# A change to a kernel

A Trainium2 kernel in Tile. Each change is traced through the code before it is run; then its result is given, and at the end why.

## The inputs

From the reference program:

~~~python
D_MODEL = 1024
BATCH = 1
SEQ = 512
DEPTH = 1
CHUNK = 64
N_META = 16
Q_BLOCK = 128
HEAD_DIM = 64
ROPE_DIM = HEAD_DIM // 4
ROPE_THETA = 500000.0
SB_HEADS = 8
DSA_HEADS = 8
KV_LATENT = 128
NOPE_DIM = HEAD_DIM - ROPE_DIM
IDX_HEADS = 8
IDX_DIM = 64
TOPK_MAX = 256
N_GROUPS = 4
EXP_PER_GROUP = 8
N_EXPERTS = N_GROUPS * EXP_PER_GROUP
TOP_E = 2
D_EXPERT = 512
EXPERT_BLOCK = 128
NORM_EPS = 1e-6
SB_W = SB_HEADS * HEAD_DIM
DSA_W = DSA_HEADS * HEAD_DIM
SPLITS = (SB_W, SB_W, SB_W, DSA_W, KV_LATENT, ROPE_DIM, IDX_HEADS * IDX_DIM, IDX_DIM, IDX_HEADS, D_MODEL, D_MODEL)
IN_WIDTH = 3 * SB_W + DSA_W + KV_LATENT + ROPE_DIM + IDX_HEADS * IDX_DIM + IDX_DIM + IDX_HEADS + 2 * D_MODEL
kernel_name = "hybrid_sb_dsa_hmoe_meta"
_drawn_inputs = setup_inputs
def setup_inputs(seed: int = 0) -> dict:
    key = jax.random.key(seed)
    ks = jax.random.split(key, 20)
    f32 = jnp.float32
    nrm = lambda k, shape, s: jax.random.normal(k, shape, f32) * s
    return {
        "x": nrm(ks[0], (BATCH, SEQ, D_MODEL), 1.0),
        "meta_tokens": nrm(ks[1], (N_META, D_MODEL), 1.0),
        "norm_mix_g": 1.0 + nrm(ks[2], (DEPTH, D_MODEL), 0.02),
        "w_in": nrm(ks[3], (DEPTH, D_MODEL, IN_WIDTH), D_MODEL ** -0.5),
        "w_uk": nrm(ks[4], (DEPTH, DSA_HEADS, KV_LATENT, NOPE_DIM), KV_LATENT ** -0.5),
        "w_uv": nrm(ks[5], (DEPTH, DSA_HEADS, KV_LATENT, HEAD_DIM), KV_LATENT ** -0.5),
        "w_up_a": nrm(ks[6], (DEPTH, SB_W, D_MODEL), SB_W ** -0.5),
        "w_up_b": nrm(ks[7], (DEPTH, DSA_W, D_MODEL), DSA_W ** -0.5),
        "w_o": nrm(ks[8], (DEPTH, D_MODEL, D_MODEL), D_MODEL ** -0.5),
        "norm_ffn_g": 1.0 + nrm(ks[9], (DEPTH, D_MODEL), 0.02),
        "w_group": nrm(ks[10], (DEPTH, D_MODEL, N_GROUPS), D_MODEL ** -0.5),
        "b_group": nrm(ks[11], (DEPTH, N_GROUPS), 0.01),
        "w_router": nrm(ks[12], (DEPTH, D_MODEL, N_EXPERTS), D_MODEL ** -0.5),
        "b_router": nrm(ks[13], (DEPTH, N_EXPERTS), 0.01),
        "w1": nrm(ks[14], (DEPTH, N_EXPERTS, D_MODEL, D_EXPERT), D_MODEL ** -0.5),
        "w3": nrm(ks[15], (DEPTH, N_EXPERTS, D_MODEL, D_EXPERT), D_MODEL ** -0.5),
        "w2": nrm(ks[16], (DEPTH, N_EXPERTS, D_EXPERT, D_MODEL), D_EXPERT ** -0.5),
        "norm_final_g": 1.0 + nrm(ks[17], (D_MODEL,), 0.02),
    }
def setup_inputs(seed=0):
    import zlib
    import numpy as np
    out = dict(_drawn_inputs(seed))
    spreads = {}
    factors = {'b_group': 3.206, 'b_router': 3.251, 'norm_final_g': 2.873}
    for name, (base, spread) in spreads.items():
        noise = np.random.default_rng([zlib.crc32(name.encode()), seed]).standard_normal(out[name].shape)
        drawn = base * np.exp(spread * noise) if base else spread * noise
        out[name] = __import__('jax').numpy.asarray(drawn.astype(out[name].dtype))
    for name, factor in factors.items():
        out[name] = (out[name] * factor).astype(out[name].dtype)
    return out
~~~

## The kernel

This version passes the check below. Parts that the changes do not touch are left out, as marked.

~~~python
from contextlib import ExitStack
import numpy as np
import concourse.bass as bass
import concourse.tile as tile
from concourse import mybir
from concourse._compat import with_exitstack
F32 = mybir.dt.float32
F32R = mybir.dt.float32r
F16 = mybir.dt.float16
BF16 = mybir.dt.bfloat16
I32 = mybir.dt.int32
U32 = mybir.dt.uint32
AF = mybir.ActivationFunctionType
ALU = mybir.AluOpType
AX = mybir.AxisListType
D = 1024
T = 512
NM = 16
NK = T + NM
NB = 4
NHEAD = 8
HD = 64
NE = 32
DE = 512
EPS = 1e-6
NEG = -1e30
SLOT = 4224
CAP = 64
MAX_OV = 16
O_QA, O_KA, O_VA, O_QB, O_CKV, O_QI, O_KI, O_GA, O_GB = 0, 512, 1024, 1536, 2048, 2192, 2704, 2776, 3800
C_ID, C_I128, C_COS, C_SIN, C_TOK, C_THR, C_TOKB, C_ONCE = 0, 128, 256, 296, 336, 344, 352, 360
C_MASK, C_ROPE, C_N = 360, 488, 616
# ... lines 33 to 54 left out
def halves(n):
    return [(0, n)] if n <= 512 else [(0, n // 2), (n // 2, n)]
GATES_A = [4, 4, 4, 4]
TOPK = [(3,), (2,), (1, 0), ()]
FAR = NE // 2 - 1
LEAD = 5
class Body:
    def __init__(self, ctx, tc, aps):
# ... lines 63 to 65 left out
        self.cp = ent(tc.tile_pool(name="cp", bufs=1))
        self.big = ent(tc.tile_pool(name="big", bufs=1))
        self.sm = ent(tc.tile_pool(name="sm", bufs=2))
        self.ps = ent(tc.tile_pool(name="ps", bufs=1, space=bass.MemoryType.PSUM))
        self.dr = ent(tc.tile_pool(name="dr", bufs=1, space=bass.MemoryType.DRAM))
        self.n = 0
        self.loads = []
        self.issued = []
        self.taken = 0
        self.how = []
        self.pre = []
        self.la = 0
        self.ahead = 4
        self.low = None
    def nm(self, s):
        self.n += 1
        return f"{s}{self.n}"
    def R(self, shape, dt=F32, s="r"):
        return self.big.tile(shape, dt, name=self.nm(s), tag="R", bufs=self.NR)
    def W(self, shape, dt=F32R, s="w"):
        return self.big.tile(shape, dt, name=self.nm(s), tag="W", bufs=self.NW)
    def P(self, shape, dt=F32, s="p"):
        return self.big.tile(shape, dt, name=self.nm(s), tag="P", bufs=self.NP)
    def A(self, shape, dt=F32, s="a"):
        return self.big.tile(shape, dt, name=self.nm(s), tag="A", bufs=self.NA)
    def H(self, shape, dt=F32, s="h"):
        return self.big.tile(shape, dt, name=self.nm(s), tag="H", bufs=self.NH)
    NR, NW, NP, NA, NH = 24, 11, 5, 4, 8
    def mm(self):
        return self.ps.tile([128, 512], F32, name=self.nm("mm"), tag="mm", bufs=5)
    def tr(self):
        return self.ps.tile([128, 512], F32, name=self.nm("tr"), tag="tr", bufs=2)
    def av(self):
        return self.ps.tile([128, 512], F32, name=self.nm("av"), tag="av", bufs=1)
    def S(self, shape, dt=F32, s="s", bufs=2, tag=None):
        return self.sm.tile(shape, dt, name=self.nm(s), tag=tag or s, bufs=bufs)
    def C(self, shape, dt=F32, s="c"):
        return self.cp.tile(shape, dt, name=self.nm(s), tag=self.nm(s), bufs=1)
    def queue(self, shape, *pieces, how=None, tile=None):
        self.loads.append((shape, pieces, tile or self.R))
        self.how.append(how or {})
    def run_ahead(self, n=None):
        want = min(len(self.loads), self.taken + (self.ahead if n is None else n))
        while len(self.issued) < want:
            shape, pieces, tile = self.loads[len(self.issued)]
            t = tile(shape, F32, "raw")
            for dst, src in pieces:
                self.nc.sync.dma_start(dst(t), src)
            self.issued.append(t)
    def take(self):
        self.run_ahead(max(self.ahead, 1))
        t = self.issued[self.taken]
        self.issued[self.taken] = None
        self.taken += 1
        self.run_ahead()
        return t
    def one(self):
        return self.pull(1)[0]
    def pull(self, k):
        while len(self.pre) < k + self.la and self.taken < len(self.loads):
            how = self.how[self.taken]
            raw = self.take()
            self.pre.append(raw if how == "raw" else self.split(raw, **how))
        r, self.pre = self.pre[:k], self.pre[k:]
        return r
    def lead(self, k=1):
        for _ in range(k):
            while self.taken < len(self.loads) and self.how[self.taken] == "raw":
                self.pre.append([self.take()])
            hi = None
            if self.taken < len(self.loads):
                raw = self.take()
                hi = self.W([128] + list(raw.shape[1:]))
                self.nc.scalar.activation(hi, raw, AF.Copy)
            self.lower()
            if hi is not None:
                self.low = raw, [hi]
                self.pre.append(self.low[1])
    def lower(self):
        if self.low:
            raw, parts = self.low
            lo = self.W([128] + list(raw.shape[1:]))
            self.nc.vector.tensor_tensor(lo, raw, parts[0].bitcast(F32), ALU.subtract)
            parts.append(lo)
            self.low = None
    def next(self):
        if not self.pre:
            self.lead()
        parts = self.pre.pop(0)
        if self.low and self.low[1] is parts:
            self.lower()
        return parts
    def split(self, raw, n=None, eng=None):
        nc = self.nc
        hi, lo = [self.W([128] + list(raw.shape[1:])) for _ in range(2)]
        r, h, l = (raw, hi, lo) if n is None else [t[:, :, :n] for t in (raw, hi, lo)]
        nc.scalar.activation(h, r, AF.Copy)
        (eng or nc.vector).tensor_tensor(l, r, h.bitcast(F32), ALU.subtract)
        return hi, lo
    def pair_split(self, hi, lo, src, scale=None):
        if scale is None:
            self.nc.scalar.activation(hi, src, AF.Copy)
            return self.nc.vector.tensor_tensor(lo, src, hi.bitcast(F32), ALU.subtract)
        else:
            self.nc.scalar.activation(hi, src, AF.Copy, scale=scale)
            self.nc.vector.scalar_tensor_tensor(lo, src, scale, hi.bitcast(F32), op0=ALU.mult, op1=ALU.subtract)
    def setup(self):
        nc, a = self.nc, self.a
# ... lines 174 to 177 left out
        self.idt = cs[:, C_ID:C_ID + 128]
        self.idb = self.C([128, 128], BF16, "idb")
        nc.vector.tensor_copy(self.idb, self.idt)
        once = self.H([128, C_N - C_ONCE], F32, "once")
        nc.scalar.dma_start(once, a["consts"][:, C_ONCE:C_N])
# ... lines 183 to 190 left out
        self.gat = [self.dr.tile([128, 8, 512], F32, name=f"gate{i}", tag=f"gate{i}") for i in range(2)]
        self.u2d = self.dr.tile([T, D], F32, name="u2d", tag="u2d")
        self.y2d = self.dr.tile([2 * T, D], F32, name="y2d", tag="y2d")
        win = a["w_in"].rearrange("(c p) n -> p c n", p=128)
        def unit(*cols, eng=None):
            for kh in range(2):
                pc, at = [], 0
                for c0, n in cols:
                    pc.append((lambda t, at=at, n=n: t[:, :, at:at + n],
                               win[:, 4 * kh:4 * kh + 4, c0:c0 + n]))
                    at += n
                self.queue([128, 4, 256], *pc, how=dict(n=at) if at < 256 else dict(eng=eng))
        def unit128(c0):
            self.queue([128, 8, 128], (lambda t: t, win[:, :, c0:c0 + 128]), how=dict(eng=nc.gpsimd) if c0 >= O_GA else None)
# ... lines 205 to 213 left out
        def gates(k):
            nonlocal n
            for i in range(n, n + k):
                unit128((O_GA if i < 8 else O_GB) + 128 * (i % 8))
            n += k
        def ups(w):
            v = a[w].rearrange("(c p) n -> p c n", p=128)
            for nh in range(2):
                for kp in range(2):
                    self.queue([128, 2, 512], (lambda t: t, v[:, 2 * kp:2 * kp + 2, 512 * nh:512 * nh + 512]))
                yield
# ... lines 225 to 243 left out
        self.expert_at = len(self.loads)
        pcs = [self.expert_pieces(a["w1"][e], a["w3"][e], a["w2"][e], i == NE - 1) for i, e in enumerate(self.experts())]
        order = []
        for e in range(NE):
            last = iter(pcs[e - 1][8:] if e > 0 else [])
            for g, (piece, c) in enumerate(zip(pcs[e][:8], self.spread(e))):
                order.append(piece)
                order += [next(last) for _ in range(c)]
        order += pcs[NE - 1][8:]
        for i, (shape, src, how) in enumerate(order):
            self.queue(shape, (lambda t: t, src), how=how, tile=self.P if 8 <= i < 8 + self.NP else None)
    def experts(self):
        return [i // 2 + 16 * (i % 2) for i in range(NE)]
    def spread(self, e):
        if e == 0:
            return [0] * 8
        return [0, 0, 1, 0, 1, 0, 1, 1] if e < NE - 1 else [0, 0, 0, 0, 0, 0, 0, 4]
    def expert_pieces(self, w1, w3, w2, cols=False):
        r = []
        for w in (w1, w3):
            v = w.rearrange("(p c) f -> p c f", p=128)
            for g in range(4):
                r.append(([128, 2, 512], v[:, 2 * g:2 * g + 2, :], None))
        v = w2.rearrange("(p c) f -> p c f", p=128)
        for g in range(4):
            if cols:
                n, c = divmod(g, 2)
                r.append(([128, 2, 512], v[:, 2 * c:2 * c + 2, 512 * n:512 * n + 512], "raw"))
            else:
                r.append(([128, 1, 1024], v[:, g:g + 1, :], "raw"))
        return r
    def rstd(self, x, rows=128):
        nc = self.nc
        junk = self.A([128, D], F32, "junk")
        ss = self.S([128, 1], F32, "ss")
        nc.scalar.activation(junk[:rows], x, AF.Square, accum_out=ss[:rows])
        ms = self.S([128, 1], F32, "ms")
        nc.vector.tensor_scalar(ms[:rows], ss[:rows], 1.0 / D, EPS, op0=ALU.mult, op1=ALU.add)
        rs = self.S([128, 1], F32, "rs")
        nc.gpsimd.tensor_tensor(rs[:rows], ms[:rows], self.nhalf[:rows], ALU.pow)
        return rs
    def warm(self):
        nc = self.nc
        z = self.H([128, 512], BF16, "zero")
        nc.vector.memset(z, 0.0)
        p = self.mm()
        for i in range(10):
            nc.tensor.matmul(p, z[:, 0:128], z, start=True, stop=True)
    def stage_u(self):
        nc, a = self.nc, self.a
# ... lines 294 to 302 left out
        for b in range(NB):
            t = self.R([128, D], F32, "x")
            nc.sync.dma_start(t, a["x"][128 * b:128 * b + 128])
            xs.append(t)
            self.run_ahead(1 if b < 2 else 0)
        self.run_ahead()
# ... lines 309 to 314 left out
        for b in range(NB + 1):
            x, rows = (xs[b], 128) if b < NB else (xm, NM)
            rs = self.rstd(x[:rows], rows)
            c0 = NM + 128 * b if b < NB else 0
            nc.vector.tensor_scalar(x[:rows], x[:rows], rs[:rows, 0:1], None, op0=ALU.mult)
            for q in range(2):
                p = self.tr()
# ... lines 322 to 334 left out
    def ust(self, c, b):
        if b < NB:
            cols = slice(NM + 128 * b, NM + 128 * b + 128)
            return self.uH[c // 2][:, c % 2, cols], self.uL[c // 2][:, c % 2, cols]
        return self.umH[:, c, :], self.umL[:, c, :]
    def proj_nat(self, blocks, n, evac):
        nc = self.nc
        w = self.pull(2)
        for i, b in enumerate(blocks):
            if i % 2 == 0:
                pt = self.mm()
            o = pt[:, 256 * (i % 2):256 * (i % 2) + n]
            for c in range(8):
                hi, lo = w[c // 4]
                sh, sl = self.ust(c, b)
                for k, (s, m) in enumerate(((sh, hi), (sh, lo), (sl, hi))):
                    nc.tensor.matmul(o, s, m[:, c % 4, :n], start=(c == 0 and k == 0), stop=(c == 7 and k == 2))
            evac(b, o)
    def proj_t(self, evac, keys=False):
        nc = self.nc
        hi, lo = self.pull(1)[0]
        for x0, x1 in [(0, 264), (264, 528)] if keys else [(NM, NK)]:
            p = self.mm()
            for c in range(8):
                uh, ul = self.uH[c // 2][:, c % 2, x0:x1], self.uL[c // 2][:, c % 2, x0:x1]
                for k, (s, m) in enumerate(((hi, uh), (hi, ul), (lo, uh))):
                    nc.tensor.matmul(p[:, :x1 - x0], s[:, c, :], m, start=(c == 0 and k == 0), stop=(c == 7 and k == 2))
            evac(x0, x1, p[:, :x1 - x0])
    def rope(self, o1, o2, x1, x2, cos, sin, shape):
# ... lines 364 to 376 left out
    def cossin(self, b0, nb):
        r = []
        for c in (C_COS, C_SIN):
            r.append(self.cs[:, c + 8 * b0:c + 8 * (b0 + nb)].rearrange("p (b f) -> p b f", b=nb))
        return r
    def stage_c(self):
# ... lines 383 to 386 left out
        def evac(b, p):
            nc.scalar.activation(cn[:, b, :] if b < NB else cm[:, 0, :], p, AF.Copy)
        self.proj_nat(list(range(5)), 216, evac)
        nc.vector.tensor_copy(self.wi, cn[:, :, 208:216])
        xt = self.P([128, 4, 2, 128], F32, "xt")
# ... lines 392 to 424 left out
    def nat_q(self):
        nc = self.nc
        t = [self.P([128, 2, 512], F32, "nat") for _ in range(2)]
        for u in range(2):
            self.proj_nat(list(range(4)), 256, lambda b, p: nc.scalar.activation(
                t[b // 2][:, b % 2, 256 * u:256 * u + 256], p, AF.Copy))
        for i in range(2):
# ... lines 432 to 437 left out
    def q_pair_from_nat(self, t, g, scale):
        p = self.tr()
        for b in range(4):
            self.nc.tensor.transpose(p[:, 128 * b:128 * b + 128], t[b // 2][:, b % 2, 128 * g:128 * g + 128], self.idt)
        return self.q_pair(p, scale)
    def q_pair(self, p, scale):
        q = self.P([128, 2, 512], F32R, "Q")
        nc = self.nc
        for i, (s, d) in enumerate(((slice(0, 64), slice(64, 128)), (slice(64, 128), slice(0, 64)))):
            nc.scalar.activation(q[s, i], p[s], AF.Copy, scale=scale)
            nc.vector.scalar_tensor_tensor(q[d, i], p[s], scale, q[s, i].bitcast(F32), op0=ALU.mult, op1=ALU.subtract)
        return q
# ... lines 450 to 463 left out
    OFF = [0, 144, 416, 816]
    def stage_scores(self):
        nc = self.nc
        self.sc = self.cp.tile([128, 1344], F32, name="score", tag="score", bufs=1)
# ... lines 468 to 504 left out
    def v_tiles(self):
        v = [self.R([128, 8, 128], F32R, "V") for _ in range(4)]
        vm = self.R([128, 8, 128], F32R, "VM")
        self.nc.gpsimd.memset(vm.bitcast(F32), 0.0)
        return v, vm
    def v_put(self, v, vm, b, p, h0, nh):
        src = p.rearrange("p (h f) -> p h f", h=nh)
        if b < NB:
            self.pair_split(v[b][:, h0:h0 + nh, 0:64], v[b][:, h0:h0 + nh, 64:128], src)
        else:
            for par in range(2):
                rows = slice(64 * par, 64 * par + 64)
                t = vm[rows, h0:h0 + nh, :].rearrange("p (g r) f -> p g r f", r=2)[:, :, par, :]
                s = src[rows].rearrange("p (g r) f -> p g r f", r=2)[:, :, par, :]
                self.pair_split(t[:, :, 0:64], t[:, :, 64:128], s)
# ... lines 520 to 557 left out
    def gate_unit(self):
        u = self.gate_n
        self.gate_n += 1
        nc = self.nc
        def evac(x0, x1, p):
            s = self.H([128, 512], F32, "gst")
            nc.scalar.activation(s, p, AF.Copy)
            nc.scalar.dma_start(self.gat[u // 8][:, u % 8, :], s)
        self.proj_t(evac)
    def a_values(self):
        v, vm = self.v_tiles()
        for u in range(2):
            self.proj_nat(list(range(5)), 256, lambda b, p: self.v_put(v, vm, b, p, 4 * u, 4))
        self.va = v, vm
        self.ya = []
# ... lines 573 to 577 left out
        def evk(x0, x1, p):
            for i in range(2):
                s = slice(64 * i, 64 * i + 64)
                for d in (s, slice(64 - 64 * i, 128 - 64 * i)):
                    nc.scalar.activation(hl[i][d, 0, x0:x1], p[s], AF.Copy)
                for d in (s, slice(64 - 64 * i, 128 - 64 * i)):
                    nc.vector.tensor_tensor(hl[i][d, 1, x0:x1], p[s], hl[i][s, 0, x0:x1].bitcast(F32), ALU.subtract)
        self.proj_t(evk, keys=True)
        return qs[0], hl
    WID = [NM + 128 * (j + 1) for j in range(4)]
    PLACE = {3: (0, 0), 2: (1, 0), 1: (2, 0), 0: (2, 544)}
    LEN = [1056, 800, 832]
    def view(self, t, j):
        k, o = self.PLACE[j]
        return t[k][:, o:o + 2 * self.WID[j]].rearrange("p (i n) -> p i n", i=2)
# ... lines 593 to 639 left out
    def b_keys(self):
        nc, a = self.nc, self.a
        uk = self.A([128, 8, 128], F32, "uk")
        nc.gpsimd.memset(uk, 0.0)
        for r in range(2):
            nc.scalar.dma_start(uk[:, :, 64 * r + 16:64 * r + 64], a["w_uk"].rearrange("h c n -> c h n"))
        self.uk = self.R([128, 8, 128], F32R, "ukH"), self.R([128, 8, 128], F32R, "ukL")
        self.pair_split(self.uk[0], self.uk[1], uk)
    def b_weights(self, nat, g):
# ... lines 649 to 652 left out
        for i in range(2):
            h = 2 * g + i
            hl = self.R([128, 2, NK], F32R, "HL")
            for x0, x1 in halves(NK):
# ... lines 657 to 661 left out
                self.pair_split(hl[:, 0, x0:x1], hl[:, 1, x0:x1], p)
            hls.append(hl)
        tl = [self.R([128, 1056], F32, "L") for _ in range(3)]
        for i in range(2):
# ... lines 666 to 684 left out
    def gate_load(self, br):
        gt = []
        for q in range(4):
            t = self.R([128, 2, 512], F32, "gate")
            self.nc.scalar.dma_start(t, self.gat[br][:, 2 * q:2 * q + 2, :])
            gt.append(t)
        for t in gt:
            self.nc.scalar.activation(t, t, AF.Tanh, scale=0.5)
        return gt
    def up_half(self, br, nh):
        nc = self.nc
        if br == 1 and nh == 0:
            self.zH, self.zL = [], []
        y = self.yb if br else self.ya
        w = self.pull(2)
        for d in range(4):
            dd = 4 * nh + d
            p = self.mm()
            for c in range(4):
                hi, lo = w[c // 2]
                wh, wl = hi[:, c % 2, 128 * d:128 * d + 128], lo[:, c % 2, 128 * d:128 * d + 128]
                for k, (s, m) in enumerate(((wh, 0), (wh, 1), (wl, 0))):
                    nc.tensor.matmul(p, s, y[c][:, m, :], start=(c == 0 and k == 0), stop=(c == 3 and k == 2))
            g = self.gt[br][dd // 2][:, dd % 2, :]
            nc.vector.scalar_tensor_tensor(g, g, 1.0, p, op0=ALU.add, op1=ALU.mult)
            if br == 1:
                o = self.gt[0][dd // 2][:, dd % 2, :]
                nc.gpsimd.tensor_tensor(o, o, g, ALU.add)
                if dd % 2 == 0:
                    self.zH.append(self.R([128, 2, 512], F32R, "zH"))
                    self.zL.append(self.R([128, 2, 512], F32R, "zL"))
                self.pair_split(self.zH[dd // 2][:, dd % 2, :], self.zL[dd // 2][:, dd % 2, :], o, 0.5)
    def stage_o(self):
        nc, a = self.nc, self.a
        self.h = []
        for b in range(NB):
            t = self.R([128, D], F32, "h")
            nc.scalar.dma_start(t, a["x"][128 * b:128 * b + 128])
            self.h.append(t)
        self.route_setup()
        self.ss = self.C([128, NB, 2], F32, "ss2")
        self.rs = self.C([128, NB], F32, "rs")
        self.X = [self.A([128, D], F32, "X") for _ in range(2)]
        for x in self.X:
            nc.gpsimd.memset(x, 0.0)
        for nh in range(2):
            w = self.pull(4)
            for b in range(NB):
                p = self.mm()
                for c in range(8):
                    hi, lo = w[c // 2]
                    sh, sl = self.zH[c // 2][:, c % 2, 128 * b:128 * b + 128], self.zL[c // 2][:, c % 2, 128 * b:128 * b + 128]
                    for k, (s, m) in enumerate(((sh, hi), (sh, lo), (sl, hi))):
                        nc.tensor.matmul(p, s, m[:, c % 2, :], start=(c == 0 and k == 0), stop=(c == 7 and k == 2))
                o = self.h[b][:, 512 * nh:512 * nh + 512]
                nc.vector.tensor_tensor(o, p, o, ALU.add)
# ... lines 741 to 744 left out
    def route_setup(self):
# ... lines 746 to 756 left out
        self.rt = self.cp.tile([128, 1344], F32, name="route", tag="score", bufs=1)
# ... lines 758 to 764 left out
        self.lm = self.rt[:, 416:544].rearrange("p (b e) -> p b e", b=NB)
        self.io512 = self.rt[:, 772:1284]
        for b in range(NB):
            nc.gpsimd.tensor_scalar(self.io512[:, 128 * b:128 * b + 128], cs[:, C_I128:C_I128 + 128],
                                    128.0 * b + 1.0, None, op0=ALU.add)
        self.br = self.rt[:, 736:772]
        nc.scalar.dma_start(self.br[:, 0:4], a["b_group"].partition_broadcast(128))
        nc.scalar.dma_start(self.br[:, 4:36], a["b_router"].partition_broadcast(128))
    def router_half(self, b, nh, h):
# ... lines 774 to 778 left out
        junk = self.A([128, 512], F32, "junk")
        nc.scalar.activation(junk, h, AF.Square, accum_out=self.ss[:, b, nh:nh + 1])
        p = self.tr()
        for i in range(4):
# ... lines 783 to 791 left out
        ms = self.S([128, 1], F32, "ms2")
        nc.vector.tensor_tensor(ms, self.ss[:, b, 0:1], self.ss[:, b, 1:2], ALU.add)
        nc.vector.tensor_scalar(ms, ms, 1.0 / D, EPS, op0=ALU.mult, op1=ALU.add)
        rs = self.rs[:, b:b + 1]
        nc.gpsimd.tensor_tensor(rs, ms, self.nhalf, ALU.pow)
        nc.vector.tensor_tensor(self.lgs[:, b, :], lp, self.lgs[:, b, :], ALU.add)
        nc.vector.scalar_tensor_tensor(self.lg[:, b, :], self.lgs[:, b, :], rs, self.br, op0=ALU.mult, op1=ALU.add)
    def choose(self):
        nc, cs = self.nc, self.cs
# ... lines 801 to 830 left out
        for b in range(NB):
            o = pp[:, 32 * b:32 * b + 32]
            nc.tensor.matmul(o, self.trib, self.os[:, b, :], start=True, stop=(b == 0))
            for bb in range(b):
                nc.tensor.matmul(o, self.onesb, self.os[:, bb, :], start=False, stop=(bb == b - 1))
        nc.vector.scalar_tensor_tensor(self.val, pp[:, 0:128].rearrange("p (b e) -> p b e", b=NB), 1.0, self.os,
                                       op0=ALU.add, op1=ALU.mult)
    def columns(self):
        nc = self.nc
        ef = self.ef.rearrange("p b k -> p (b k)")
        self.par = self.S([128, 8], F32, "par", bufs=1)
        col = self.S([128, 8], F32, "col", bufs=1)
        nc.vector.tensor_scalar(self.par, ef, 16.0, None, op0=ALU.is_ge)
        nc.vector.scalar_tensor_tensor(col, self.par, -16.0, ef, op0=ALU.mult, op1=ALU.add)
        n2 = [128, 8, 16]
        self.cb = self.H(n2, F32, "cb")
        nc.vector.tensor_tensor(self.cb, self.cs[:, C_I128:C_I128 + 16].unsqueeze(1).to_broadcast(n2), col.unsqueeze(2).to_broadcast(n2), ALU.is_equal)
    def gates(self):
        nc = self.nc
        d = self.S([128, NB, 6], F32, "gd", bufs=1)
        nc.vector.tensor_tensor(d[:, :, 0:4], self.lg[:, :, 0:4], self.gm.unsqueeze(2).to_broadcast([128, NB, 4]), ALU.subtract)
        nc.vector.tensor_tensor(d[:, :, 4:6], self.e8[:, :, 0:2], self.e8[:, :, 0:1].to_broadcast([128, NB, 2]), ALU.subtract)
        nc.scalar.activation(d, d, AF.Exp)
        return d
    def tables(self, d):
        nc, cs = self.nc, self.cs
        n8 = [128, NB, 2, 32]
        v = self.S([128, 8], F32, "v", bufs=1)
        t = self.H(n8, F32, "look")
        nc.vector.tensor_tensor(t, self.eh, self.val.unsqueeze(2).to_broadcast(n8), ALU.mult)
        nc.vector.tensor_reduce(v, t.rearrange("p b k e -> p (b k) e"), axis=AX.X, op=ALU.add)
        out = self.S([128, 8], F32, "out", bufs=1)
        nc.vector.tensor_scalar(out, v, float(CAP), 1024.0, op0=ALU.is_gt, op1=ALU.mult)
        nc.vector.scalar_tensor_tensor(v, v, -1.0, out, op0=ALU.add, op1=ALU.add)
        nc.vector.scalar_tensor_tensor(v, self.par, float(CAP), v, op0=ALU.mult, op1=ALU.add)
        s = self.S([128, NB, 2], F32, "gs2", bufs=1)
        nc.vector.tensor_reduce(s[:, :, 0], d[:, :, 0:4], axis=AX.X, op=ALU.add)
        nc.vector.tensor_reduce(s[:, :, 1], d[:, :, 4:6], axis=AX.X, op=ALU.add)
        den = self.S([128, NB], F32, "den", bufs=1)
        nc.vector.tensor_tensor(den, s[:, :, 0], s[:, :, 1], ALU.mult)
        nc.vector.reciprocal(den, den)
        self.vec = self.S([128, NB, 2, 4], F32, "vec", bufs=1)
        tok = cs[:, C_TOK:C_TOK + 8].rearrange("p (k b) -> p b k", k=2)
        nc.scalar.activation(self.vec[:, :, :, 0], tok[:, :, 0:1].to_broadcast([128, NB, 2]), AF.Copy)
        nc.scalar.activation(self.vec[:, :, :, 2], self.rs.unsqueeze(2).to_broadcast([128, NB, 2]), AF.Copy)
        nc.scalar.activation(self.vec[:, :, :, 3], tok, AF.Copy)
        nc.vector.tensor_tensor(self.vec[:, :, :, 1], d[:, :, 4:6], den.unsqueeze(2).to_broadcast([128, NB, 2]), ALU.mult)
        self.lead(2)
        io = cs[:, C_I128:C_I128 + 128]
        n = [128, 8, 4, 16]
        cv = self.H(n, F32, "cv")
        nc.vector.tensor_tensor(cv, self.cb.unsqueeze(2).to_broadcast(n),
                                self.vec.rearrange("p b k n -> p (b k) n").unsqueeze(3).to_broadcast(n), ALU.mult)
        tp = self.av()[:, 0:64]
        for q in range(2):
            rh = self.H([128, 4, 128], F32, "rowoh")
            n = [128, 4, 128]
            nc.vector.tensor_tensor(rh, io.unsqueeze(1).to_broadcast(n), v[:, 4 * q:4 * q + 4].unsqueeze(2).to_broadcast(n), ALU.is_equal)
            for k in range(4):
                i = 4 * q + k
                nc.tensor.matmul(tp, rh[:, k, :], cv[:, i].rearrange("p k n -> p (k n)"), start=(i == 0), stop=(i == 7))
        self.lead()
        swish = self.S([128, 8], F32, "swish", bufs=1)
        nc.scalar.activation(swish, self.par, AF.Silu)
        self.tab = self.C([128, 2, 16], F32, "tab")
        nc.vector.tensor_copy(self.tab.rearrange("p k n -> p (k n)"), tp[:, 0:32])
        self.rss = self.C([64, 2, 16], F32, "rss")
        for r in range(2):
            nc.vector.tensor_copy(self.rss[:, r, :], tp[64 * r:64 * r + 64, 32:48])
        it = self.S([128, 16], F32, "itab", bufs=1)
        nc.vector.tensor_scalar(it, self.tab[:, 0], 0.0, 4095.0, op0=ALU.is_equal, op1=ALU.mult)
        self.idx = self.C([128, 16], I32, "idx")
        nc.vector.scalar_tensor_tensor(self.idx, self.tab[:, 0], -1.0, it, op0=ALU.add, op1=ALU.add)
        self.idy = self.C([128, 16], I32, "idy")
        nc.vector.scalar_tensor_tensor(self.idy, tp[:, 48:64], -1.0, it, op0=ALU.add, op1=ALU.add)
# ... lines 906 to 937 left out
    def few_rows(self, val, nr):
        nc = self.nc
        n = nr * CAP
        s = self.H([128, NB, nr, CAP], BF16, "S")
        m = [128, NB, nr, CAP]
        i1 = self.cs[:, C_I128 + 1:C_I128 + 1 + CAP].unsqueeze(1).unsqueeze(1).to_broadcast(m)
        nc.vector.tensor_tensor(s, i1, val.unsqueeze(3).to_broadcast(m), ALU.is_equal)
        tp = self.av()[0:n, 0:1]
        st = [s[:, b].rearrange("p r n -> p (r n)") for b in range(NB)]
        for b in range(NB):
            for k in range(2):
                nc.tensor.matmul(tp, st[b], self.tokb[:, NB * k + b:NB * k + b + 1], start=(b + k == 0), stop=(b + k == NB))
        ix = self.S([128, 1], I32, "ixr")
        self.last_dve = nc.vector.tensor_scalar(ix[0:n], tp, 4095.0, None, op0=ALU.add)
        return st, tp, ix
    def gather(self, x, ix, n):
        self.nc.gpsimd.indirect_dma_start(
            out=x[0:n], out_offset=None, in_=self.u2d[:, :],
            in_offset=bass.IndirectOffsetOnAxis(ap=ix, axis=0), bounds_check=T - 1, oob_is_err=False)
    def clear_far(self):
        z = self.R([128, D], F32, "z")
        self.nc.gpsimd.memset(z, 0.0)
        y = self.y2d.rearrange("(p a) d -> p a d", a=8)
        for a in range(0, 8, 2):
            self.nc.sync.dma_start(y[:, a:a + 2, :], z.unsqueeze(1).to_broadcast([128, 2, D]))
    def scatter(self, y, p):
        self.nc.gpsimd.indirect_dma_start(
            out=self.y2d[:, :], out_offset=bass.IndirectOffsetOnAxis(ap=self.idy[:, p:p + 1], axis=0), in_=y,
            in_offset=None, bounds_check=2 * T - 1, oob_is_err=False)
    def fetch_far(self):
        for k in range(2):
            for b in range(NB):
                r = T * k + 128 * b
                self.nc.gpsimd.dma_start(self.h[b], self.y2d[r:r + 128, :], accum_op=ALU.add)
    def tokens(self, tk, rows):
        st = self.H([128, T], F32R, "ST")
        self.nc.gpsimd.tensor_scalar(st[0:rows], self.io512[0:rows], tk[0:rows, 0:1], None, op0=ALU.is_equal)
        return st
    def x_turn(self, x):
        nc = self.nc
        xv = x.rearrange("t (p c) -> t c p", c=8)
        ps = []
        for q in range(2):
            p = self.tr()
            for i in range(4):
                nc.tensor.transpose(p[:, 128 * i:128 * i + 128], xv[:, 4 * q + i, :], self.idt)
            ps.append(p.rearrange("p (c r n) -> p c r n", c=4, r=2))
        return ps
    def x_split(self, ps, pool):
        xs = [pool([128, 4, 2, 2, 64], F32R, "xs") for _ in range(2)]
        for r in range(2):
            for t, src in zip(xs, ps):
                i = self.pair_split(t[:, :, r, 0, :], t[:, :, r, 1, :], src[:, :, r, :])
                if r == 0:
                    self.last_xs = i
        return xs
    def up_piece(self, p, xs, par, g, hi, lo):
        for c in range(2):
            st = xs[(2 * g + c) // 4][:, (2 * g + c) % 4, par].rearrange("p s n -> p (s n)")
            self.nc.tensor.matmul(p, st, hi[:, c, :], start=(g == 0 and c == 0), stop=False)
            self.nc.tensor.matmul(p, st, lo[:, c, :], start=False, stop=(g == 3 and c == 1))
    def low_rows(self, p):
        t = self.H([64, 512], F32, "etmp")
        self.nc.scalar.activation(t, p[64:128], AF.Copy)
        return t
    def up(self, xs, par, get):
        p = self.mm()
        for g in range(4):
            self.up_piece(p, xs, par, g, *get())
        t = self.low_rows(p)
        self.nc.vector.tensor_tensor(t, p[0:64], t, ALU.add)
        return t
    def gated(self, g1, g3, rs):
        hid = self.H([64, 512], F32, "hid")
        self.nc.vector.scalar_tensor_tensor(hid, g3, rs, g1, op0=ALU.mult, op1=ALU.mult)
        return hid.rearrange("t (p c) -> t c p", c=4)
    def turned(self, hid, r):
        nc = self.nc
        p = self.tr()
        for c in range(4):
            nc.tensor.transpose(p[:, 64 * c:64 * c + 64], hid[:, c, :], self.idt[:64, :64])
        t = self.hT[r]
        nc.scalar.activation(t[:, :, 64 * r:64 * r + 64], p[:, 0:256].rearrange("p (c n) -> p c n", c=4), AF.Copy)
        return t
    def down_piece(self, ht, w2, o, c, first, last):
        for n in range(2):
            self.nc.tensor.matmul(o[n], ht[:, c, :], w2[:, 0, 512 * n:512 * n + 512], start=(first and c == 0), stop=(last and c == 3))
    def scaled(self, o, gate, y=None, cols=range(2)):
        nc = self.nc
        y = y or [self.P([128, D], F32R, "Y") for _ in range(2)]
        for n in cols:
            hi, lo = [t[:, 512 * n:512 * n + 512] for t in y]
            nc.scalar.activation(hi, o[n], AF.Copy, scale=gate)
            nc.vector.scalar_tensor_tensor(lo, o[n], gate, hi.bitcast(F32), op0=ALU.mult, op1=ALU.subtract)
        return y
    def combine(self, rows, group, after=None, cols=range(2)):
        nc = self.nc
        for b in range(NB):
            for n in cols:
                p = self.mm()
                k, last = 0, 2 * len(group) - 1
                for st, y in group:
                    for t in y:
                        nc.tensor.matmul(p, st[0:rows, 128 * b:128 * b + 128], t[0:rows, 512 * n:512 * n + 512], start=(k == 0), stop=(k == last))
                        k += 1
                h = self.h[b][:, 512 * n:512 * n + 512]
                nc.vector.tensor_tensor(h, p, h, ALU.add)
                if after:
                    after(b, n, h)
    def stage_moe(self):
        nc = self.nc
        self.hT = [self.H([128, 4, 128], F32, "hT") for _ in range(2)]
        for t in self.hT:
            nc.gpsimd.memset(t, 0.0)
        with self.tc.manual_schedule(engines={nc.tensor.engine, nc.scalar.engine, nc.vector.engine}):
            _, _, ix = self.few_rows(self.val[:, :, 0::16], 2)
            self.gather(self.X[0], ix[:, 0:1], 128)
            self.tables(self.gates())
            self.lead(2)
            xs = self.x_split(self.x_turn(self.X[0]), self.A)
            self.lead(LEAD - 3)
            hid = None
            for e in range(NE - 1):
                xs, hid = self.expert(e, xs, hid)
                if e == 5:
                    self.overflow()
            self.ending(xs, hid)
        n = nc.values_load(self.nov[0:1, 0:1], min_val=0, max_val=MAX_OV - 1)
        with self.tc.For_i(0, n, 1) as i:
            self.overflow_block(i)
    def expert(self, e, xs, hid):
        nc = self.nc
        pr, par = divmod(e, 2)
        rs = self.rss[:, par, pr:pr + 1]
        nx, ht = xs, None
        if par == 0 and pr + 1 < NE // 2:
            self.gather(self.X[(pr + 1) % 2], self.idx[:, pr + 1:pr + 2], 128)
        c = 0
        for g, k in enumerate(self.spread(e)):
            if g % 4 == 0:
                p = self.mm()
            self.up_piece(p, xs, par, g % 4, *self.next())
            if g == 1 and hid is not None:
                ht = self.turned(hid, (e - 1) % 2)
            if g % 4 == 3:
                t = self.low_rows(p)
            self.lead()
            if g % 4 == 3:
                nc.vector.tensor_tensor(t, p[0:64], t, ALU.add)
            if g == 3:
                g1 = t
                nc.scalar.activation(g1, g1, AF.Silu, scale=rs)
                if par == 1:
                    ps = self.x_turn(self.X[(pr + 1) % 2])
            if g == 5 and par == 1:
                nx = self.x_split(ps, self.A if pr % 2 else self.P)
            if g == 7:
                hid = self.gated(g1, t, rs)
            if ht is not None:
                for _ in range(k):
                    if c == 0 and e % 2 == 1:
                        self.o = [self.mm() for _ in range(2)]
                    self.down_piece(ht, self.next()[0], self.o, c, e % 2 == 1, e % 2 == 0)
                    c += 1
        if c == 4 and e % 2 == 0:
            self.far(self.o, e // 2 - 1)
        return nx, hid
    def far(self, o, p):
        gate = self.tab[:, 1, p:p + 1]
        y = self.P([128, D], F32, "far")
        self.nc.scalar.activation(y[:, 0:512], o[0], AF.Copy, scale=gate)
        self.nc.vector.tensor_scalar(y[:, 512:], o[1], gate, None, op0=ALU.mult)
        self.scatter(y, p)
    def ending(self, xs, hid):
        nc = self.nc
        p = NE // 2 - 1
        self.gf = self.A([128, D], F32, "gfin")
        nc.gpsimd.dma_start(self.gf, self.a["norm_final_g"].partition_broadcast(128))
        self.fetch_far()
        tg = self.tab[:, :, p]
        st = self.tokens(tg, 128)
        rs = self.rss[:, 1, p:p + 1]
        t = []
        for g in range(8):
            if g % 4 == 0:
                q = self.mm()
            self.up_piece(q, xs, 1, g % 4, *self.next())
            if g % 4 == 3:
                t.append(self.low_rows(q))
            self.lead()
            if g % 4 == 3:
                nc.vector.tensor_tensor(t[-1], q[0:64], t[-1], ALU.add)
            if g == 3:
                nc.scalar.activation(t[0], t[0], AF.Silu, scale=rs)
                ht = self.turned(hid, 0)
        hid = self.gated(t[0], t[1], rs)
        o = [self.mm() for _ in range(2)]
        for c in range(4):
            self.down_piece(ht, self.next()[0], o, c, True, False)
        hs = self.turned(hid, 1)
        y = [self.R([128, D], F32R, "Y") for _ in range(2)]
        self.ss = self.S([128, NB, 2], F32, "sso", bufs=1)
        self.done = []
        for n in range(2):
            cols = slice(512 * n, 512 * n + 512)
            for k in range(2):
                w2 = self.next()[0]
                for c in range(2):
                    nc.tensor.matmul(o[n], hs[:, 2 * k + c, :], w2[:, c, :], start=False, stop=(k == 1 and c == 1))
            self.scaled(o, tg[:, 1:2], y, [n])
            for b in range(NB):
                ps = self.mm() if b % 2 else self.tr()
                for j, t in enumerate(y):
                    nc.tensor.matmul(ps, st[:, 128 * b:128 * b + 128], t[:, cols], start=(j == 0), stop=(j == 1))
                h = self.h[b][:, cols]
                nc.vector.tensor_tensor(h, ps, h, ALU.add)
                self.norm(b, n, h)
    def norm(self, b, n, h):
        nc, a, ss = self.nc, self.a, self.ss
        junk = self.H([128, 512], F32, "junk")
        nc.scalar.activation(junk, h, AF.Square, scale=1.0 / 32, accum_out=ss[:, b, n:n + 1])
        if n == 0:
            nc.gpsimd.tensor_scalar(ss[:, b, 0:1], ss[:, b, 0:1], EPS, None, op0=ALU.add)
            self.done.append(self.R([128, D], F32, "out"))
            (nc.gpsimd if b < 3 else nc.vector).tensor_tensor(self.done[b][:, 0:512], h, self.gf[:, 0:512], ALU.mult)
            return
        ms = self.S([128, 1], F32, "ms2")
        nc.gpsimd.tensor_tensor(ms, ss[:, b, 1:2], ss[:, b, 0:1], ALU.add)
        rs = self.S([128, 1], F32, "rs2")
        nc.gpsimd.tensor_tensor(rs, ms, self.nhalf, ALU.pow)
        o = self.done[b]
        nc.scalar.activation(o[:, 0:512], o[:, 0:512], AF.Copy, scale=rs[:, 0:1])
        nc.vector.scalar_tensor_tensor(o[:, 512:], h, rs[:, 0:1], self.gf[:, 512:], op0=ALU.mult, op1=ALU.mult)
        nc.sync.dma_start(a["out"][128 * b:128 * b + 128, :], o)
    def overflow_block(self, i):
        nc, a, cs = self.nc, self.a, self.cs
        e = nc.sync.value_load(self.ove[0:1, bass.ds(i, 1)], min_val=0, max_val=NE - 1)
        ov = self.S([128, 2], F32, "ovi", bufs=1)
        for k in range(2):
# ... lines 1177 to 1182 left out
        gt = self.S([128, NB, 3], F32, "ovg", bufs=1)
        nc.vector.tensor_copy(gt[:, :, 1], self.rs)
        nc.vector.tensor_copy(gt[:, :, 2], cs[:, C_TOK:C_TOK + NB])
        nc.vector.tensor_tensor(t, self.val, oh.unsqueeze(1).to_broadcast(n), ALU.mult)
# ... lines 1187 to 1192 left out
        _, _, ix = self.few_rows(val.unsqueeze(2), 1)
# ... lines 1194 to 1207 left out
        def get():
            shape, src, how = next(pieces)
            t = self.R(shape, F32, "raw")
            nc.sync.dma_start(t, src)
            return t if how == "raw" else self.split(t)
        g1 = self.up(xs, 0, get)
        nc.scalar.activation(g1, g1, AF.Silu, scale=gs[0:64, 1:2])
        ht = self.turned(self.gated(g1, self.up(xs, 0, get), gs[0:64, 1:2]), 0)
        o = [self.mm() for _ in range(2)]
        for c in range(4):
            self.down_piece(ht, get(), o, c, True, True)
        y = self.scaled(o, gs[:, 0:1])
        self.done = []
        for n in range(2):
            self.combine(64, [(st, y)], self.norm, [n])
@with_exitstack
def block_kernel(ctx: ExitStack, tc: tile.TileContext, **aps):
    s = Body(ctx, tc, aps)
    s.warm()
    s.setup()
    s.stage_u()
    s.stage_c()
    s.stage_scores()
    hp = tc.high_priority
    aw = s.a_weights(*s.a_qk())
    s.a_values()
    s.clear_far()
    for g in range(4):
        if g < 3:
            nxt = s.a_weights(*s.a_qk())
        else:
            nat = s.nat_q()
            s.b_keys()
            nxt = s.b_weights(nat, 0)
        with hp(offset=100):
            s.attend(aw, *s.va, g, "ya", s.ya)
        for _ in range(GATES_A[g]):
            s.gate_unit()
        for j in TOPK[g]:
            s.stage_topk(j)
        aw = nxt
    s.b_values()
    for g in range(4):
        if g < 3:
            nxt = s.b_weights(nat, g + 1)
        with hp(offset=200):
            s.attend(aw, *s.vb, g, "yb", s.yb)
        if g == 0:
            s.gt = [s.gate_load(0)]
        if g < 2:
            s.up_half(0, g)
        aw = nxt
    s.gt.append(s.gate_load(1))
    s.up_half(1, 0)
    s.up_half(1, 1)
    s.ahead = 10
    s.stage_o()
    s.ahead = s.NR
    s.stage_moe()
_INS = ["x", "meta_tokens", "norm_mix_g", "w_in", "w_uk", "w_uv", "w_up_a", "w_up_b", "w_o", "norm_ffn_g",
        "w_group", "b_group", "w_router", "b_router", "w1", "w3", "w2", "norm_final_g"]
_LAYERED = ("norm_mix_g", "w_in", "w_uk", "w_uv", "w_up_a", "w_up_b", "w_o", "norm_ffn_g",
            "w_group", "b_group", "w_router", "b_router", "w1", "w3", "w2", "x")
def kernel(**inputs):
# ... lines 1272 to 1276 left out
    for name in _INS:
        a = _np.ascontiguousarray(inputs[name])
        arrays[f"in_{name}"] = a
        ap = nc.dram_tensor(f"in_{name}", a.shape, mybir.dt.from_np(a.dtype), kind="ExternalInput").ap()
# ... lines 1281 to 1283 left out
    aps["consts"] = nc.dram_tensor("in_consts", c.shape, F32, kind="ExternalInput").ap()
    out = nc.dram_tensor("out", (1, T, D), F32, kind="ExternalOutput").ap()
    aps["out"] = out[0]
    with tile.TileContext(nc, schedule_with_timeline_sim=True) as tc:
        block_kernel(tc, **aps)
    r = _run(nc, [arrays], core_ids=[0])
    return r.results[0]["out"]
~~~

## The check

Each version is built for the chip and then run in the instruction-level simulator with its race detector on. The run must end, and the outputs must be finite and agree with the reference within bounds. A version can fail by a data race, a semaphore race, a deadlock, NaN or inf, wrong values, a read of memory that it has not written, or a refusal by the build. The simulator fills memory that was never written with NaN and refuses most reads of bytes that still belong to an earlier tile. Tile gives a tile its slot at its first write; tiles of one tag take their slots in the order in which the code first writes them, while other ready work may be reordered; a deadlock over slots is found when the kernel is built.

## Change 1, to the kernel above

~~~diff
--- before.py
+++ after.py
@@ -77,6 +77,7 @@
         self.la = 0
         self.ahead = 4
         self.low = None
+        self.lows = 0
     def nm(self, s):
         self.n += 1
         return f"{s}{self.n}"
@@ -144,7 +145,8 @@
     def lower(self):
         if self.low:
             raw, parts = self.low
-            lo = self.W([128] + list(raw.shape[1:]))
+            self.lows += 1
+            lo = (self.W if self.lows % 6 else self.R)([128] + list(raw.shape[1:]), F32R, "lo")
             self.nc.vector.tensor_tensor(lo, raw, parts[0].bitcast(F32), ALU.subtract)
             parts.append(lo)
             self.low = None
@@ -257,7 +259,7 @@
     def spread(self, e):
         if e == 0:
             return [0] * 8
-        return [0, 0, 1, 0, 1, 0, 1, 1] if e < NE - 1 else [0, 0, 0, 0, 0, 0, 0, 4]
+        return [0, 0, 0, 1, 1, 0, 1, 1] if e < NE - 1 else [0, 0, 0, 0, 0, 0, 0, 4]
     def expert_pieces(self, w1, w3, w2, cols=False):
         r = []
         for w in (w1, w3):
@@ -845,6 +847,10 @@
         n2 = [128, 8, 16]
         self.cb = self.H(n2, F32, "cb")
         nc.vector.tensor_tensor(self.cb, self.cs[:, C_I128:C_I128 + 16].unsqueeze(1).to_broadcast(n2), col.unsqueeze(2).to_broadcast(n2), ALU.is_equal)
+    def busy(self, n):
+        p = self.mm()
+        for _ in range(n):
+            self.nc.tensor.matmul(p, self.idb, self.io512.bitcast(BF16)[:, 0:512], start=True, stop=True)
     def gates(self):
         nc = self.nc
         d = self.S([128, NB, 6], F32, "gd", bufs=1)
@@ -875,7 +881,6 @@
         nc.scalar.activation(self.vec[:, :, :, 2], self.rs.unsqueeze(2).to_broadcast([128, NB, 2]), AF.Copy)
         nc.scalar.activation(self.vec[:, :, :, 3], tok, AF.Copy)
         nc.vector.tensor_tensor(self.vec[:, :, :, 1], d[:, :, 4:6], den.unsqueeze(2).to_broadcast([128, NB, 2]), ALU.mult)
-        self.lead(2)
         io = cs[:, C_I128:C_I128 + 128]
         n = [128, 8, 4, 16]
         cv = self.H(n, F32, "cv")
@@ -889,7 +894,6 @@
             for k in range(4):
                 i = 4 * q + k
                 nc.tensor.matmul(tp, rh[:, k, :], cv[:, i].rearrange("p k n -> p (k n)"), start=(i == 0), stop=(i == 7))
-        self.lead()
         swish = self.S([128, 8], F32, "swish", bufs=1)
         nc.scalar.activation(swish, self.par, AF.Silu)
         self.tab = self.C([128, 2, 16], F32, "tab")
@@ -965,10 +969,13 @@
             out=self.y2d[:, :], out_offset=bass.IndirectOffsetOnAxis(ap=self.idy[:, p:p + 1], axis=0), in_=y,
             in_offset=None, bounds_check=2 * T - 1, oob_is_err=False)
     def fetch_far(self):
-        for k in range(2):
-            for b in range(NB):
+        self.back = []
+        for b in range(NB):
+            for k in range(2):
+                t = self.R([128, D], F32, "back")
                 r = T * k + 128 * b
-                self.nc.gpsimd.dma_start(self.h[b], self.y2d[r:r + 128, :], accum_op=ALU.add)
+                self.nc.gpsimd.dma_start(t, self.y2d[r:r + 128, :])
+                self.back.append((self.h[b], t))
     def tokens(self, tk, rows):
         st = self.H([128, T], F32R, "ST")
         self.nc.gpsimd.tensor_scalar(st[0:rows], self.io512[0:rows], tk[0:rows, 0:1], None, op0=ALU.is_equal)
@@ -1052,10 +1059,12 @@
         with self.tc.manual_schedule(engines={nc.tensor.engine, nc.scalar.engine, nc.vector.engine}):
             _, _, ix = self.few_rows(self.val[:, :, 0::16], 2)
             self.gather(self.X[0], ix[:, 0:1], 128)
+            self.busy(12)
             self.tables(self.gates())
-            self.lead(2)
+            self.busy(24)
+            self.lead(LEAD - 1)
             xs = self.x_split(self.x_turn(self.X[0]), self.A)
-            self.lead(LEAD - 3)
+            self.lead()
             hid = None
             for e in range(NE - 1):
                 xs, hid = self.expert(e, xs, hid)
@@ -1077,13 +1086,14 @@
             if g % 4 == 0:
                 p = self.mm()
             self.up_piece(p, xs, par, g % 4, *self.next())
-            if g == 1 and hid is not None:
+            if g == 2 and hid is not None:
                 ht = self.turned(hid, (e - 1) % 2)
             if g % 4 == 3:
                 t = self.low_rows(p)
+                nc.vector.tensor_tensor(t, p[0:64], t, ALU.add)
+            if g == 7:
+                hid = self.gated(g1, t, rs)
             self.lead()
-            if g % 4 == 3:
-                nc.vector.tensor_tensor(t, p[0:64], t, ALU.add)
             if g == 3:
                 g1 = t
                 nc.scalar.activation(g1, g1, AF.Silu, scale=rs)
@@ -1091,8 +1101,6 @@
                     ps = self.x_turn(self.X[(pr + 1) % 2])
             if g == 5 and par == 1:
                 nx = self.x_split(ps, self.A if pr % 2 else self.P)
-            if g == 7:
-                hid = self.gated(g1, t, rs)
             if ht is not None:
                 for _ in range(k):
                     if c == 0 and e % 2 == 1:
@@ -1131,13 +1139,15 @@
                 nc.scalar.activation(t[0], t[0], AF.Silu, scale=rs)
                 ht = self.turned(hid, 0)
         hid = self.gated(t[0], t[1], rs)
+        for h, back in self.back:
+            nc.vector.tensor_tensor(h, back, h, ALU.add)
         o = [self.mm() for _ in range(2)]
         for c in range(4):
             self.down_piece(ht, self.next()[0], o, c, True, False)
         hs = self.turned(hid, 1)
         y = [self.R([128, D], F32R, "Y") for _ in range(2)]
         self.ss = self.S([128, NB, 2], F32, "sso", bufs=1)
-        self.done = []
+        self.done, self.ends = [], []
         for n in range(2):
             cols = slice(512 * n, 512 * n + 512)
             for k in range(2):
@@ -1152,6 +1162,8 @@
                 h = self.h[b][:, cols]
                 nc.vector.tensor_tensor(h, ps, h, ALU.add)
                 self.norm(b, n, h)
+        for b, h in self.ends:
+            self.norm_end(b, h)
     def norm(self, b, n, h):
         nc, a, ss = self.nc, self.a, self.ss
         junk = self.H([128, 512], F32, "junk")
@@ -1161,6 +1173,9 @@
             self.done.append(self.R([128, D], F32, "out"))
             (nc.gpsimd if b < 3 else nc.vector).tensor_tensor(self.done[b][:, 0:512], h, self.gf[:, 0:512], ALU.mult)
             return
+        self.ends.append((b, h))
+    def norm_end(self, b, h):
+        nc, a, ss = self.nc, self.a, self.ss
         ms = self.S([128, 1], F32, "ms2")
         nc.gpsimd.tensor_tensor(ms, ss[:, b, 1:2], ss[:, b, 0:1], ALU.add)
         rs = self.S([128, 1], F32, "rs2")
@@ -1217,9 +1232,11 @@
         for c in range(4):
             self.down_piece(ht, get(), o, c, True, True)
         y = self.scaled(o, gs[:, 0:1])
-        self.done = []
+        self.done, self.ends = [], []
         for n in range(2):
             self.combine(64, [(st, y)], self.norm, [n])
+        for b, h in self.ends:
+            self.norm_end(b, h)
 @with_exitstack
 def block_kernel(ctx: ExitStack, tc: tile.TileContext, **aps):
     s = Body(ctx, tc, aps)
~~~

### Trace

1. Hunks in order.
- `__init__`: new counter `self.lows`.
- `lower`: every sixth `lo` comes from tag R instead of W, dtype F32R.
- `spread`: the w2 piece moves from g=2 to g=3; used by the load queue and by `expert`.
- New `busy`: one `mm` tile, matmuls of `idb` by a BF16 view of `io512`.
- `tables`: two removals, `lead(2)` and `lead()`.
- `fetch_far`: eight R tiles `back`, plain DMAs from `y2d`, no accumulate.
- `stage_moe`: `busy(12)`, `busy(24)`, `lead(4)`, `lead()`.
- `expert`: `turned` at g=2; the add and `gated` move ahead of `lead`.
- `ending`: eight adds into `h`; `ends` list; `norm_end` after the loops.
- `norm` split in two; `overflow_block` calls `norm_end` after both `combine` calls.

2. Lead count. Before: 2+1+2+2 = 7 calls. After: 4+1 = 5. `next` calls `lead` when `pre` is empty and `lower` when the popped entry is `self.low[1]`. With five entries ahead, the popped entry has both parts. The removed calls take only their `hi`/`lo` writes with them, and those writes now come later. W pressure falls: after `lead()` five `hi` and four `lo` are live, nine of NW=11. In the loop `next` pops a pair, its readers are issued, then `lead` writes two more.

3. Queue order against consumption. Order for e=1: up0..up3, D0, up4, D1, up5, up6, D2, up7, D3. In `expert`, g=3 has k=1 and `ht` was set at g=2, so D0 is popped after up3, D1 after up4, D2 after up6, D3 after up7. The two agree and c reaches 4. For e=0 all k are 0. For e=31 the order is eight ups and four w2 pieces of expert 30, then four "cols" pieces, which `ending` pops in that order. `gated(g1, t, rs)` at g=7 reads `g1`, bound at g=3, and `t` just summed. Values are unchanged.

4. `mm` slots, bufs=5. At e=1: p(g0), then `self.o` (two tiles) first written at g=3, p(g4). At e=2: p(g0), p(g4), with `o` held until `far`. Does moving `o` from g=2 to g=3 close a cycle? Live at most: two `o`, the current p, the previous p, whose readers are issued before the next p is written. Four of five. The two `busy` tiles have no reader and are free after their last matmul.

5. `busy` operands. `io512 = rt[:, 772:1284]` is written in `route_setup` by four GpSimd ops covering 512 fp32 columns. The BF16 view has 1024 columns; `[:, 0:512]` covers fp32 columns 0..255, values 1.0..256.0. Such integers need at most 8 significant bits, so the low halves are 0 and the high halves are finite bf16. `idb` is BF16, written in `setup`. Both operands are BF16 in SBUF, N=512 fills one bank, each matmul has `start=True`. PE neighbours write `av` and `tr` tiles, other banks. Nothing reads p.

6. `fetch_far` data. `y2d` is zeroed by `clear_far` and written by `scatter`; the reads of the same DRAM tile stay where the accumulating reads were. The adds `h = back + h` run over both k for each b, before the `combine`-style adds and `norm`. The sum is the same up to order of addition.

7. R slots, NR=24: can the eight `back` tiles get slots? `s.ahead = s.NR` gives a look-ahead of 24 pieces. `h` holds four R tiles through the stage. Raw tiles are written in code order at `run_ahead`. Total loads: 32×12 = 384. At entry to `ending`, the pieces not yet popped are the last sixteen (8 ups, 4+4 raw), all issued already since 16 < 24. Of these, five `lead` calls ahead means up0..up4 are taken; up0..up3 have `hi` and `lo` written, so their raws are releasable. up4's raw awaits `lower`. `ove`/`nov` come from `overflow`, left out.

8. Count at `fetch_far`. Raws held: up4..up7 (4) and eight w2 raws (8) = 12. `h` = 4. R `lo` tiles: among the live lowers at most one in six. Counting `lows`: each expert gives 8; up piece j (global, from 1) is R when j%6 = 0. Expert 31 has j = 249..256; 252 (up3) is R, already written before `ending`. Sum: 12+4+1 = 17. Eight `back` make 25 against 24. The eighth `back` must wait for a release.

9. Is that wait a cycle? The release can come from up4's raw, by `lower` in the first `lead` of `ending` (g=0), which writes j=253, a W tile. It needs a W slot freed by up0's matmuls, which depend on no `back`. Later j=254..256 are W too, so raws up5..up7 and the R `lo` of up3 also free: five slots. No R write falls between `back` and the adds; `y` and `out` come after them. The `back` DMAs sit on the GpSimd queue; `tokens` (GpSimd, not manually ordered) is read only late, after the adds. So the eighth `back` gets a slot with room for up to four unseen R holders. After the adds: 8 raws + 4 h + 2 `y` + 4 `out` = 18.

10. R `lo` in the steady loop. Is a `lo` in R queued behind raws that cannot be released? First writes in tag R follow code order. In `lead`, `take` increments `taken` to n and `run_ahead` issues raws up to index n+23, each an R tile. Then `lower` writes `lo` in R, after those raws. Before that write, every raw up to n+23 must have received a slot. Raws with index n..n+23 are 24 tiles not yet taken; their readers come later in the code on ACT, DVE and PE, which `manual_schedule` keeps in code order. The five P-tagged pieces (i=8..12) leave the window early. Also held: four `h`, the raw just taken, the raw being lowered, w2 raws in `pre`.

11. Real numbers. Take j=18 (expert 2, up1). The window of untaken pieces lies near queue positions 23..46, past the P pieces: 24 R raws plus 4 `h` = 28 > 24. The last of them can be written only after earlier untaken raws are released. Those need their `lower` on DVE, which follows this `lower` in the fixed DVE order. This `lower` cannot write `lo` until all those raws are written and a further slot is free. The first case, j=6, at e=0 g=1: taken=7 past `expert_at`, window 7..30, minus five P pieces = 19 raws, plus raws 5 and 6, plus 4 `h` = 25, and `lo` the 26th. Raw 5 needs this very `lower`; raw 6 needs the next; `h` is held. No slot frees. The passing code writes no R tile on these engines while the window is full.

12. `norm_end`: `ss`, `done[b]`, `h` (second half) are all written earlier; `ms2`/`rs2` with bufs=2 are read in turn. This closes cleanly.

13. Weighing. Steps 2–9 and 12 close. Steps 10–11 give a slot cycle in tag R at the sixth `lower`: the DVE write waits for a slot that only itself or later DVE work can free. The build should report a deadlock.

Verdict before the run: it deadlocks (chance of passing: 22 in 100).

### Result

The version deadlocked.

~~~text
DeadlockException: Deadlock detected!
Tile raw1072_5415 (needed by I-5416, InstDMACopy from kernel.py::114) is waiting for a slot of tag 'R' of pool 'big' (bufs=24); all of that tag's slots are held by h897_4702, h898_4704, h899_4706, h900_4708, raw1039_5327, raw1040_5329, raw1041_5331, raw1042_5333, raw1043_5335, raw1044_5337, raw1045_5339, raw1046_5341, raw1047_5343, raw1048_5345, raw1049_5347, raw1050_5349, raw1052_5353, raw1055_5359, raw1058_5365, raw1065_5391, raw1069_5405, raw928_4765, raw955_4947, raw958_4953.
If the tiles on a line above must be live at the same time, raise bufs= for their tag or give some of them another tag.
  line 1304, in kernel: with tile.TileContext(nc, schedule_with_timeline_sim=True) as tc:
~~~

## Trying a fix

Step 11 found this: raw1072 is its piece 30. The 24 holders are h897 to h900, raw928, raw955, raw958 (pieces 5 to 7), and seventeen raws from raw1039 to raw1069 (13 to 29). The look-ahead must leave tag R room for `lo`.

~~~diff
--- before.py
+++ after.py
@@ -1280,5 +1280,5 @@
     s.ahead = 10
     s.stage_o()
-    s.ahead = s.NR
+    s.ahead = 11
     s.stage_moe()
 _INS = ["x", "meta_tokens", "norm_mix_g", "w_in", "w_uk", "w_uv", "w_up_a", "w_up_b", "w_o", "norm_ffn_g",
~~~

At an R `lower` in the steady loop: 11 untaken raws, two awaiting subtraction, at most four w2 raws in `pre`, four `h` and the new `lo` make 22 of 24. At `ending` eleven pieces are untaken, so all are issued; with `back` the count is 25, and the eighth waits for up4's raw, which `lower` frees into W. An R holder in a left-out line or another hidden fault remains possible, but two spare slots make passing likely. Chance of passing: 77 in 100.

The patched version passed the check.

The run confirms that the passed check no longer sees a slot cycle; it does not test the margin of two slots or the left-out lines separately, and the patched version was not run on a chip. The patch cures the fault and keeps every hunk of the change. It gives up look-ahead: at most 11 untaken pieces instead of 24. No other printed line needs the same mend.

## Why change 1 failed

The rule that decides the case is the check's: tiles of one tag are first written in code order. A `lo` in tag R therefore waits behind every raw whose load `run_ahead` placed before it in the code, even one that still has no slot.

In the kernel before the change the look-ahead of `s.NR` also outran the slots of R. There `lo` came from W, so `lower` could finish and release its raw for the next load.

On a chip. The build stops while the instructions are being ordered, so no program exists and nothing reaches a chip.

The trace in hindsight. Step 11 decided it: "19 raws, plus raws 5 and 6, plus 4 `h` = 25". Four clauses are false, without effect on the verdict. Step 7's 384 counts the expert pieces alone, since `setup` queues other loads before `expert_at`. Step 11's "Those need their `lower` on DVE" holds only for the up pieces: a w2 raw is never lowered, and `down_piece` releases it on PE, behind up pieces that need a later `lower`. Step 2's "only" leaves out the `take` in each removed `lead`, which also issues raws through `run_ahead`. Step 9's `lo` 253 does not need a W slot from up0: W then holds `hi` of up0..up4 and `lo` of up0..up2, 8 tiles, and the first `lead` of `ending` makes 10 of 11.

Step 10 assumed that `manual_schedule` keeps code order; `raw955` still being held agrees. Step 5 assumed the `C_I128` values, which no printed line sets, and the closing sentence of step 7 covers the left-out `overflow`.

The trace named no second fault. The patched version keeps the code of steps 2–6 and 12, and its pass in the simulator agrees with what they conclude. The failing build stopped before the 25 of step 8. The patched version keeps that count, and its pass agrees with step 9 that the wait of the eighth `back` is no cycle.

To carry over. When a tile moves into a tag that a prefetch also uses, list that tag's holders at the tile's first write, including every tile earlier in code order that still waits for its slot. Check that enough of them are released by work that does not wait for that write.
